# A change to a kernel

A Trainium2 kernel in raw Bass. Each change is traced through the code before it is run; then its result is given, and at the end why.

## The inputs

From the reference program:

~~~python
D_MODEL = 1024
BATCH = 1
SEQ = 512
DEPTH = 1
CHUNK = 64
MEM_LEN = 256
Q_BLOCK = 128
EPS = 1e-6
RET_HEADS = 4
RET_DK = D_MODEL // RET_HEADS
RET_DV = 2 * RET_DK
RET_THETA_BASE = 10000.0
DIFF_HEADS = 8
DIFF_DK = D_MODEL // (2 * DIFF_HEADS)
DIFF_DV = 2 * DIFF_DK
ROPE_THETA = 500000.0
ROT_DIM = DIFF_DK // 4
LAMBDA_INIT_SCALE = 0.1
MEM_HEADS = 4
MEM_DH = D_MODEL // MEM_HEADS
D_FF = 2816
N_BRANCHES = 3
RET_QK_W = RET_HEADS * RET_DK
RET_V_W = RET_HEADS * RET_DV
DIFF_QK_W = DIFF_HEADS * 2 * DIFF_DK
DIFF_V_W = DIFF_HEADS * DIFF_DV
MEM_Q_W = MEM_HEADS * MEM_DH
GATE_W = N_BRANCHES * D_MODEL
IN_SPLITS = (RET_QK_W, RET_QK_W, RET_V_W, RET_V_W, DIFF_QK_W, DIFF_QK_W, DIFF_V_W, MEM_Q_W, GATE_W)
D_IN = int(sum(IN_SPLITS))
IN_OFFSETS = tuple(int(o) for o in np.cumsum(IN_SPLITS)[:-1])
DEPTH_2 = 2
A_HEADS = 4
A_DK = 128
A_DV = 128
CONV_K = 4
B_HEADS = 4
B_DK = 128
B_DV = 128
C_HEADS = 16
C_KV_HEADS = 4
C_GROUP = C_HEADS // C_KV_HEADS
C_HD = 64
def setup_inputs(seed=0):
    out = dict(first_inputs(seed))
    for name, value in second_inputs(seed + 1).items():
        if name != "x":
            out[name + "_2"] = value
    return out
def setup_inputs(seed=0):
    import zlib
    import numpy as np
    out = dict(_drawn_inputs(seed))
    spreads = {}
    factors = {'b_gate': 8.0,
     'mem_norm': 8.0,
     'mem_q_norm': 8.0,
     'mem_k_norm': 8.0,
     'i_bias_b_2': 200.0,
     'diff_q_norm': 7.387,
     'diff_k_norm': 8.0,
     'diff_lambda_q1': 6.206,
     'diff_lambda_k1': 8.0,
     'diff_lambda_q2': 6.114,
     'diff_lambda_k2': 8.0,
     'diff_subln': 6.778,
     'ffn2_norm': 7.231,
     'sinks_c_2': 2.765}
    for name, (base, spread) in spreads.items():
        noise = np.random.default_rng([zlib.crc32(name.encode()), seed]).standard_normal(out[name].shape)
        drawn = base * np.exp(spread * noise) if base else spread * noise
        out[name] = __import__('jax').numpy.asarray(drawn.astype(out[name].dtype))
    for name, factor in factors.items():
        out[name] = (out[name] * factor).astype(out[name].dtype)
    return out
~~~

## The kernel

This version passes the check below. Parts that the changes do not touch are left out, as marked.

~~~python
from contextlib import ExitStack
import math
import numpy as np
import concourse.bass as bass
from concourse import mybir
F32 = mybir.dt.float32
F32R = mybir.dt.float32r
I32 = mybir.dt.int32
ALU = mybir.AluOpType
ACT = mybir.ActivationFunctionType
AX = mybir.AxisListType.X
T = 512
D = 1024
EPS = 1e-6
PT = 4
RR = 4
RS = 6
# ... lines 18 to 25 left out
def constants():
# ... lines 27 to 51 left out
    dm = np.zeros((128, 4, 4, 128), np.float32)
# ... lines 53 to 112 left out
VOFF = {}
NVEC = 0
for _k, _n, _ in VEC:
    VOFF[_k] = NVEC
    NVEC += _n
KNOWN = {}
class Marks:
    def __init__(self, ctx, nc, known):
        self.ctx, self.nc, self.known = ctx, nc, known
        self.sems, self.count, self.value, self.step = {}, {}, {}, 0
    def sem(self, part):
        if part not in self.sems:
            self.sems[part] = self.ctx.enter_context(self.nc.semaphore(part))
        return self.sems[part]
    def up(self, engine, name, *i, by=1):
        part = engine + "_" + name.partition("_")[0]
        self.count[part] = self.count.get(part, 0) + by
        assert (name, *i) not in self.value, (name, *i)
        self.value[name, *i] = part, self.count[part], self.step
        return self.sem(part), by
    def at(self, name, *i):
        if not self.known:
            return self.sem("any"), 1
        part, count, _ = self.known[name, *i]
        return self.sem(part), count
# ... lines 138 to 142 left out
WG, WU, WD = ("ffn1_w_gate", "ffn2_w_gate"), ("ffn1_w_up", "ffn2_w_up"), ("ffn1_w_down", "ffn2_w_down")
O_RQ, O_RK, O_RV, O_RG, O_DQ, O_DK, O_DV, O_MQ, O_G = 0, 1024, 2048, 4096, 6144, 7168, 8192, 9216, 10240
BOFF = 2056
MQS = (0, 1, 4, 2, 3, 5, 6, 7)
# ... lines 147 to 163 stand in the diff
    for h in range(4):
        if h == 0:
            p += [("r_open", k) for k in range(8)] + [("fac", "nmix"), ("r_lin", 0, 3), ("bc", "nmix"), ("r_tab",)]
# ... lines 167 to 181 left out
def plan_diff():
    wide = [x for m in range(8) for x in (("g", 0, m), ("r_out", 3, m))] + [("g", 1, m) for m in range(8)] + [("mq", m) for m in range(3)]
# ... lines 184 to 187 left out
        before = f[:2] if f[0][0] == "r_out" else f[:1]
# ... lines 189 to 221 left out
def plan_ab():
# ... lines 223 to 227 left out
    wide = {}
    def pair(a, b, fills, xs):
# ... lines 230 to 245 left out
    def ml(h, first=True):
# ... lines 247 to 276 left out
def plan_swa():
    p = [("so", k) for k in range(8)] + [("fac", "nc1"), ("sl", 1), ("bc", "nc1"), ("sq", 8), ("sq", 9), ("sq", 0), ("sq", 1)]
    p += [("sv", k) for k in range(8)] + [("sr", 8), ("sr", 9), ("sr", 0), ("sr", 1), ("ss", 0), ("ss", 1)]
    def step(n):
# ... lines 281 to 332 left out
STEPS = split(plan())
def between(a, b):
    return STEPS[STEPS.index(a):STEPS.index(b)] if b else STEPS[STEPS.index(a):]
ORDER = [
# ... lines 337 to 362 left out
    [
# ... lines 364 to 366 left out
        ("mx", 0, 1), ("mkn", 3), ("ms", 0, 2), ("mx", 0, 2), ("ms", 0, 3), ("mx", 0, 3), ("mt", 0, 0), ("ms", 1, 0), ("mx", 1, 0), ("mt", 0, 1),
        ("ms", 1, 1), ("mx", 1, 1), ("mt", 0, 2), ("ms", 1, 2), ("mt", 0, 3), ("g", 2, 0), ("mx", 1, 2), ("mo", 0), ("ms", 1, 3), ("mx", 1, 3),
        ("ms", 2, 0), ("mx", 2, 0), ("mt", 1, 0), ("mt", 1, 1), ("ms", 2, 1), ("mx", 2, 1), ("mt", 1, 2), ("ms", 2, 2), ("mx", 2, 2), ("mt", 1, 3),
        ("g", 2, 1), ("mo", 1), ("mt", 2, 0), ("ms", 2, 3), ("mx", 2, 3), ("ms", 3, 0), ("mt", 2, 1), ("mt", 2, 2), ("ms", 3, 1), ("mx", 3, 0),
        ("mx", 3, 1), ("ms", 3, 2), ("ms", 3, 3), ("mt", 2, 3), ("mx", 3, 2), ("mx", 3, 3), ("g", 2, 2),
# ... lines 372 to 378 stand in the diff
        ("m_v", 0, 3), ("m_v", 0, 4), ("m_v", 0, 5), ("m_v", 0, 1), ("c", 0, 2), ("fk", 0), ("m_v", 0, 2), ("gv", 1), ("m_v", 0, 6), ("fq", 0),
        ("m_v", 0, 7), ("c", 1, 1), ("gs",), ("n", 0), ("c", 1, 0), ("m_q", 0), ("dec", 0), ("fk", 1), ("kk", 0), ("LT", 0), ("c", 1, 2), ("fq", 1),
# ... lines 381 to 440 left out
PLAN = (between(STEPS[0], ("d_v", 0))
# ... lines 442 to 490 left out
def turns(engine):
    place = {s: n + LATE[engine][s] + math.copysign(0.5, LATE[engine][s]) if s in LATE[engine] else n for n, s in enumerate(PLAN)}
    return sorted((p, min(n, math.floor(p)), s) for n, (s, p) in enumerate(place.items()))
MUL, ADD, SUB, MAX, MIN, POW = ALU.mult, ALU.add, ALU.subtract, ALU.max, ALU.min, ALU.pow
# ... lines 495 to 498 left out
def program(nc, x_in, mem_in, p_in, pos1, pos2, lam_in, vec_in, cst_in, dm_in, wst, out, total, dry=False):
    blocks = []
    with ExitStack() as ctx:
        sb = lambda n, s, d=F32: ctx.enter_context(nc.sbuf_tensor(n, s, d))
        PS = ctx.enter_context(nc.psum_tensor("PS", [128, 8, 512], F32))
# ... lines 504 to 511 stand in the diff
        TAB = sb("TAB", [128, 4, T])
        VC = sb("VC", [128, NVEC])
# ... lines 514 to 516 left out
        RBT = sb("RBT", [128, T + 256])
        RB, RBM = RBT[:, 0:T], RBT[:, T:T + 256]
# ... lines 519 to 521 left out
        marks = Marks(ctx, nc, {} if dry else KNOWN)
        at = marks.at
# ... lines 524 to 526 left out
        vcol = lambda k, i=0: VC[:, VOFF[k] + i:VOFF[k] + i + 1]
# ... lines 528 to 530 left out
        as4 = lambda ap: ap.rearrange("p (a c) -> p a c", c=128)
        f32 = lambda ap: ap.bitcast(F32)
        x, acc, ar, tmp, tab = [(lambda i, a=a: a[:, i, :]) for a in (X, ACC, AR, TMP, TAB)]
        DM = AR[:, 16:20, :].rearrange("p a t -> p (a t)")
        memv = AR[:, 16:20, :].rearrange("p a t -> p (a t)").rearrange("p (k t) -> p k t", k=8)
        mkv = AR[:, 8:12, :].rearrange("p a t -> p (a t)").rearrange("p (k t) -> p k t", k=8)
        mem_p = lambda i: AR[:, 18 + i // 2, 256 * (i % 2):256 * (i % 2) + 256]
# ... lines 538 to 543 stand in the diff
        lv_x, lv_u = [(lambda h, n=n: half(slot(h, "X"), n)) for n in range(2)]
        lv_t = lambda h: half(slot(h, "T"), 0)
        p_sum = lambda h: ar((18, 19, 5, 14)[h])
        convs = [tuple(s[1:]) for s in PLAN if s[0] == "c"]
# ... lines 548 to 557 left out
        NORM = {"n1": ("a", 1 / D, 8, 4, 1, 1.0), "nmix": ("b", 1 / D, 8, 4, 1, 1.0), "nmem": ("c", 1 / D, 8, 2, 1, 1.0),
# ... lines 559 to 573 left out
        def nw(n):
            st, _, _, nt, ncol, _ = NORM[n]
# ... lines 576 to 594 left out
        def added(l, m):
            return ("x_ple", 1, m) if l else ("lo", "nc1", m)
        def sq(n, k):
            if n == "n1":
                return ar(k)
# ... lines 600 to 606 stand in the diff
            given[i] = turn[0]
            before, last_out[i], bank_of[label] = last_out[i], label, i
            return [before] if before else []
        def psum(*label):
            return PS[:, bank_of[label], :]
        def tensor(e):
            def up(name, *i):
                return marks.up("pe", name, *i)
            def bank(*label):
                for mark in lend(label):
                    e.wait_ge(*at(*mark))
# ... lines 618 to 640 stand in the diff
                hh, ll = (HH, HL) if opd == "H" else (AH, AL)
                for j, k in enumerate(ks):
                    w = block(name, l, rowlist[j] if rowlist else [(rows + 128 * j, 1, 128)], cols)
                    hi, lo = need(k) if need else (None, None)
                    if hi:
                        e.wait_ge(*at(*hi))
                    z = mm3(o, w, hh[:, k, 0:n], ll[:, k, 0:n], j == 0, j == len(ks) - 1, lo)
                z.then_inc(*up("mm", *done))
            def row_of(outs, k, first, last, tiles, opd, need=None, done=None, rowlist=None):
                hh, ll = (HH, HL) if opd == "H" else (AH, AL)
                for j, (o, (name, l, cols)) in enumerate(zip(outs, tiles)):
                    w = block(name, l, rowlist[k] if rowlist else [(128 * k, 1, 128)], cols)
                    hi, lo = need if need and j == 0 else (None, None)
                    if hi:
                        e.wait_ge(*at(*hi))
                    z = mm3(o, w, hh[:, k, :], ll[:, k, :], first, last, lo)
                if done:
                    z.then_inc(*up("mm", *done))
# ... lines 659 to 674 stand in the diff
                if done:
                    z.then_inc(*up("mm", *done))
            def columns(o, col, q, ind, first, nt=4):
# ... lines 678 to 693 left out
            cc = lambda c0, n=128: [(c0, 1, n)]
            opened = {}
            sel = lambda h: CST[0:4, C_ID + h:C_ID + h + 1].to_broadcast([4, 128])
            e.wait_ge(*at("warm"))
            for _ in range(WARM):
# ... lines 699 to 705 stand in the diff
                    o = bank("var", n)
                    e.wait_ge(*at("gathered_fin" if n in ("nfin", "n1") else "gathered", n, last(n)))
                    if last(n) == K - 1:
                        across(o, sq(n, 0)).then_inc(*up("mm", "fac", n))
                    else:
                        columns(o, 0, sq(n, 0), one1, True, NORM[n][3])
                        e.wait_ge(*at("square", n, K - 1))
                        columns(o, 0, sq(n, K - 1), one1, False, NORM[n][3]).then_inc(*up("mm", "fac", n))
                elif kind == "bc":
                    spread(i[0], ("rb", i[0]), ("bc", i[0]))
                elif kind == "f_open":
                    f, k = i
                    n = ("n1", "nff")[f]
                    if k == 0:
                        opened[kind] = [bank(w, f, m) for m in (0, 1) for w in ("gate", "up")]
                    tiles = [(w[f], 0, cc(128 * m)) for m in (0, 1) for w in (WG, WU)]
                    row_of(opened[kind], k, k == 0, k == 7, tiles, "H", (("hi", n, k), ("lo", n, k)), ("f_open", f) if k == 7 else None)
                elif kind == "f_extra":
# ... lines 724 to 733 stand in the diff
                    lin(("down", f, gi, m), ("x_ffn", f, gi, m), WD[f], 0, cc(128 * m), [4 * (gi % 2) + j for j in range(len(g))], "A",
                        (lambda k: (("act_hi", f, g[k % 4]), ("act_lo", f, g[k % 4]))) if m == 0 else None, rows=128 * g[0])
                elif kind == "r_open":
# ... lines 737 to 739 left out
                    tiles = [("w_in", 0, [(O_RQ, 2, 128)]), ("w_in", 0, [(O_RQ + 1, 2, 128)]), ("w_in", 0, [(O_RK, 2, 128)])]
# ... lines 741 to 807 left out
                elif kind == "d_sc":
                    h, q = i
                    nk = 128 * (q + 1)
                    for r in range(2):
                        o, lo = bank("d_exp", h, q, r), 64 * r
# ... lines 813 to 904 left out
                elif kind == "ab_open":
# ... lines 906 to 908 left out
                    tiles = [("w_in_ab_2", 0, cc(512 * j)) for j in range(3)]
# ... lines 910 to 982 left out
                elif kind == "l":
                    h, lv, part = i
                    c, T_, U_, X_ = lv_c(h), lv_t(h), lv_u(h), lv_x(h)
                    L, U = as4(slot(h, "L")), as4(slot(h, "U"))
                    lo, hi = slice(0, 64), slice(64, 128)
# ... lines 988 to 1034 left out
                elif kind == "s":
                    h, t, part = i
# ... lines 1037 to 1174 left out
                elif kind == "ss":
                    u, ip = i[0] // 2, i[0] % 2
                    kt = ar(8 + u // 4)
                    for f in range(2):
                        o, lo = bank(*(("s_sink", i[0]) if f else ("s_scaled", i[0], 0))), 64 * f
# ... lines 1180 to 1210 left out
        s_v = AR[:, 10:12, :].rearrange("p a t -> p (a t)").rearrange("p (t c) -> p t c", t=4)
        s_p = lambda n: (AR[:, 12 + 2 * (n % 4):14 + 2 * (n % 4), :] if n % 4 < 2 else ACC[:, 2 * (n % 4) - 4:2 * (n % 4) - 2, :]).rearrange(
# ... lines 1213 to 1218 stand in the diff
            def tt(o, a, b, op):
                return e.tensor_tensor(o, a, b, op)
            def ts(o, a, s1, s2, op0, op1=None):
                return e.tensor_scalar(o, a, s1, s2, op0, op1) if op1 is not None else e.tensor_scalar(o, a, s1, None, op0)
            def stt(o, a, s, b, op0, op1):
                return e.scalar_tensor_tensor(out=o, in0=a, scalar=s, in1=b, op0=op0, op1=op1)
            def sums(n):
                _, _, _, nt, nc_, _ = NORM[n]
                return psum("var", n)[:, 0:64 * nt].rearrange("p (t c) -> p t c", t=nt)[:, :, 0:nc_]
            def summed(n):
                e.wait_ge(*at("mm", "fac", n))
# ... lines 1230 to 1232 left out
            def d_added(h, j):
                o = psum(*(("d_added", h, 1) if j else ("d_wide", h))).rearrange("p (t g c) -> p t g c", t=4, g=2)
                e.wait_ge(*(at("mm", "fac", ("nd", h)) if j else at("mm", "d_across", h)))
                e.reduce_sum(nsum(("nd", h))[:, :, 2 * j:2 * j + 2], o, AX).then_inc(*up("d_added", h, j))
            def variance(n, done=None):
# ... lines 1238 to 1240 left out
                if n[0] == "nd":
# ... lines 1242 to 1245 left out
                    stt(nwt(n, 0)[:, :, 0:2], nsum(n)[:, :, 0:2], 64.0 * mult, eps_mix[:, :, 0:2], MUL, ADD).then_inc(*up("var", n))
                elif n[0] == "nq":
                    ts(nq_eps(n[1]), summed(n), 128.0 * EPS * mult, 128.0 * EPS * EPS, MUL, ADD).then_inc(*up("var", n))
                elif n[0] in ("nr", "nk") or last(n) == NORM[n][2] - 1:
                    ts(nwt(n, 0), summed(n), mult, EPS, MUL, ADD).then_inc(*up("var", n))
                elif n == "nqm":
                    e.wait_ge(*at("mm", *done))
                    ts(nwt(n, 0), sums(n), 256.0 * mult, 256.0 * EPS, MUL, ADD).then_inc(*up("var", n))
                else:
                    e.wait_ge(*at("mm", *(done or ("fac", n))))
                    ts(nwt(n, 0), sums(n), mult, EPS, MUL, ADD).then_inc(*up("var", n))
            def scaled_variance(n, eps):
# ... lines 1258 to 1260 left out
                stt(nwt(n, 0), summed(n), NORM[n][1] / post ** 2, eps, MUL, ADD).then_inc(*up("var", n))
            def low(n, k, src, w):
                e.wait_ge(*at("hi", n, k))
                stt(HL[:, k, :], src, w, f32(HH[:, k, :]), MUL, SUB).then_inc(*up("lo", n, k))
            def gather(n, k):
                e.wait_ge(*at("square", n, k))
                if k > 1:
                    e.wait_ge(*at("gathered_fin", n, k - 1))
                tt(sq(n, 0), sq(n, 0), sq(n, k), ADD).then_inc(*up("gathered_fin", n, k))
# ... lines 1270 to 1273 left out
            bc4 = lambda k: VC[:, VOFF[k]:VOFF[k] + 4].unsqueeze(1).to_broadcast([128, 4, 4])
            v4 = lambda i: SC[:, i, :].rearrange("p (t h) -> p t h", t=4)
            z2 = lambda i: Z[:, i, :].rearrange("p (a t h) -> p a t h", a=2, t=4)
            of_head = lambda i, h: v4(i)[:, :, h:h + 1].to_broadcast([128, 4, 128])
# ... lines 1278 to 1286 stand in the diff
                        e.wait_ge(*at("nfin_eps"))
                        scaled_variance(n, nwt("na", 2))
                    else:
                        variance(n)
                    if n == "nfin":
                        e.wait_ge(*at("var", n))
                        ts(nwt("na", 2), nwt(n, 0), EPS, None, MUL).then_inc(*up("nfin_eps"))
                elif kind == "bc":
                    n = i[0]
                    e.wait_ge(*at("mm", "bc", n))
                    if n == "nmem":
                        e.tensor_copy(RBM, psum("rb", n)[:, 0:256]).then_inc(*up("rb", n))
                    elif n not in ("nab", "ns0", "nco", "ns1"):
                        e.tensor_copy(RB, psum("rb", n)).then_inc(*up("rb", n))
                    if n not in ("nab", "ns0", "nco", "ns1"):
                        e.wait_ge(*at("rb", n))
                elif kind == "f_open":
                    f, k = i
                    if f == 0:
                        if k == 4:
                            e.wait_ge(*at("cst"))
# ... lines 1308 to 1322 stand in the diff
                elif kind == "f_down":
                    f, gi, m = i
                    e.wait_ge(*at("mm", "down", f, gi, m))
                    if gi:
                        e.wait_ge(*at("x_ffn", f, gi - 1, m))
                    stt(x(m), psum("x_ffn", f, gi, m), 0.5, x(m), MUL, ADD).then_inc(*up("x_ffn", f, gi, m))
                    if gi == 5 and f == 0:
                        e.wait_ge(*at("x_ffn", f, gi, m))
                        low("nmix", m, x(m), vcol("mix", m))
                    elif gi == 5:
                        if 0 < m <= last("nfin"):
                            gather("nfin", m)
                        e.wait_ge(*at("x_ffn", f, gi, m))
                        low("na", m, x(m), small("d", "fg", 8)[:, m:m + 1])
                elif kind == "tab":
# ... lines 1338 to 1345 left out
                    if j < 2 - f:
# ... lines 1347 to 1349 left out
                        ts(ar(2), ar(1), CST[:, inv:inv + 1], None, MUL).then_inc(*up("angle", f, j, 1))
                        e.wait_ge(*at("angle", f, j, 1))
                        ts(ar(3), ar(2), 1.0 / (2 * math.pi), MAGIC, MUL, ADD).then_inc(*up("angle", f, j, 2))
# ... lines 1353 to 1685 left out
                elif kind == "LT":
                    h = i[0]
                    L, o, lo, hi = as4(slot(h, "L")), as4(psum("LT", h)), slice(0, 64), slice(64, 128)
# ... lines 1689 to 1713 left out
                elif kind == "l":
                    h, lv, part = i
                    c, T_, U_, U = lv_c(h), lv_t(h), lv_u(h), as4(slot(h, "U"))
                    lo, hi = slice(0, 64), slice(64, 128)
# ... lines 1718 to 1753 left out
                elif kind == "s":
                    h, t, part = i
# ... lines 1756 to 1916 left out
                elif kind == "ss":
# ... lines 1918 to 1941 left out
                    ts(st[:, 2, :], top, -1.0, None, MUL).then_inc(*up("s_neg", n))
                    tt(s4(3), sk, t4, SUB).then_inc(*up("s_sink", n))
# ... lines 1944 to 1956 left out
                elif kind == "sc":
# ... lines 1958 to 1968 stand in the diff
            def act(o, a, f, bias=None, scale=1.0, accum=None):
                kw = {"scale": scale}
                if bias is not None:
                    kw["bias"] = bias
                if accum is not None:
                    kw["accum_out"] = accum
                return e.activation(o, a, f, **kw)
            def square(n, k, src, scale=1.0):
                nt = NORM[n][3]
                if k > 2 and n != "n1":
                    e.wait_ge(*at("gathered_fin" if n == "nfin" else "gathered", n, k - 2))
                act(sq(n, k)[:, 0:128 * nt], src, ACT.Square, scale=scale).then_inc(*up("square", n, k))
            def high(n, k, src, w):
                act(HH[:, k, :], src, ACT.Copy, scale=w).then_inc(*up("hi", n, k))
            gains = lambda i: vcol("gains", i)
            panels = 0
            e.wait_ge(*at("vec"))
            for marks.step, s, (kind, *i) in turns("scalar"):
                if kind == "f_open" and i[0] == 0:
                    k = i[1]
                    e.wait_ge(*at(f"x{k}"))
                    high("n1", k, x(k), vcol("ffn1", k))
# ... lines 1991 to 2002 stand in the diff
                    e.wait_ge(*at("act", f, m))
                    if j == 0 and gi > 1:
                        e.wait_ge(*at("mm", "down", f, gi - 2, 7))
                    elif j == 0 and f:
                        e.wait_ge(*at("mm", "wo", 7))
                    act(AH[:, 4 * (gi % 2) + j, :], tmp(2 + m % 2), ACT.Copy).then_inc(*up("act_hi", f, m))
                elif kind == "f_down" and i[1] == 5:
# ... lines 2010 to 2016 stand in the diff
                    else:
# ... lines 2018 to 2034 left out
                elif kind == "r_v" and i[1] == 7:
# ... lines 2036 to 2041 left out
                    for t in range(4):
                        act(ar(4 + t), psum("r_v", h, t), ACT.Copy, scale=nr("nmix")[:, t, 0:1]).then_inc(*up("r_v", h, t))
# ... lines 2044 to 2201 left out
                elif kind == "l" and i[1] and i[2] == 0:
                    h, lv, _ = i
# ... lines 2204 to 2339 left out
                elif kind == "sp":
                    u = i[0]
                    e.wait_ge(*at("mm", "swa_rb", u))
                    act(s_rec(u), psum("swa_rb", u), ACT.Copy).then_inc(*up("swa_rb", u))
                elif kind == "sc":
                    u = i[0]
                    e.wait_ge(*at("swa_scaled", u))
                    act(AH[:, u, :], psum("swa_lo", u), ACT.Copy).then_inc(*up("swa_hi", u))
        def gpsimd(e):
            def up(name, *i):
                return marks.up("pool", name, *i)
            def tt(o, a, b, op):
                return e.tensor_tensor(o, a, b, op)
# ... lines 2353 to 2358 left out
            def power(n):
# ... lines 2360 to 2365 left out
                else:
                    tt(w[:, 1, :], w[:, 0, :], neghalf.to_broadcast([128, nc_]), POW).then_inc(*up("factor", n))
            panels = 0
            e.wait_ge(*at("vec"))
# ... lines 2370 to 2378 stand in the diff
                elif kind in ("r_fac", "d_f", "d_t1", "fk", "zf", "m_f"):
# ... lines 2380 to 2385 stand in the diff
                    e.wait_ge(*at("act_hi", f, m))
                    tt(AL[:, k, :], tmp(2 + m % 2), f32(AH[:, k, :]), SUB).then_inc(*up("act_lo", f, m))
                elif kind == "f_down" and i[1] == 5 and 0 < i[2] <= last(("nmix", "na")[i[0]]):
# ... lines 2389 to 2399 left out
                elif kind == "r_fin":
                    h = i[0]
                    for m in range(4):
                        k = 4 * (h % 2) + m
                        e.wait_ge(*at("r_hi", h, m))
                        tt(AL[:, k, :], tmp(m), f32(AH[:, k, :]), SUB).then_inc(*up("r_lo", h, m))
# ... lines 2406 to 2410 left out
                elif kind == "d_t2":
                    h = i[0]
                    e.wait_ge(*at("do_hi", h))
                    tt(AL[:, h, :], tmp(6), f32(AH[:, h, :]), SUB).then_inc(*up("do_lo", h))
# ... lines 2415 to 2443 left out
                elif kind == "u":
# ... lines 2445 to 2447 left out
                    tt(AL[:, k, :], tmp(m % 4), f32(AH[:, k, :]), SUB).then_inc(*up("u_lo", l, m))
# ... lines 2449 to 2460 left out
                elif kind == "sx":
# ... lines 2462 to 2466 left out
                    e.tensor_copy(half(s_rec(n // 2), n % 2), st[:, 5, :].unsqueeze(2).to_broadcast([128, 4, 64])).then_inc(*up("s_rec", n))
# ... lines 2468 to 2472 left out
        def sync(e):
            def land(name, *i):
                return marks.up("dma", name, *i, by=16)
# ... lines 2476 to 2486 stand in the diff
                if k < 4:
                    panel(k)
                    panels += 1
# ... lines 2490 to 2506 stand in the diff
                elif kind == "ple":
                    l, t = i
                    pv = p_in[l].rearrange("(k p) t -> p k t", p=128)
                    if t == 0:
                        e.wait_ge(*(at("mm", "fac", ("nq", 3)) if l == 0 else at("s_roped", 7)))
                    else:
                        e.wait_ge(*at("u_lo", l, 31))
                    for k in range(2):
                        e.dma_start(tmp(2 + k), pv[:, k, :]).then_inc(*land(f"p{k}", l, t))
                elif kind == "e" and i[0] == 1:
                    m = i[1]
                    e.wait_ge(*at("x_ple", 1, m))
                    e.dma_start(ov[:, m, :], x(m)).then_inc(*land("out", m))
# ... lines 2520 to 2536 left out
    for j, (name, l, rows, cols) in enumerate(blocks):
# ... lines 2538 to 2547 left out
def _declare(bacc, npan):
# ... lines 2549 to 2554 left out
    args = [nc.dram_tensor(f"in_{k}", s, d, kind="ExternalInput").ap() for k, (s, d) in shapes.items()]
    args.append(nc.dram_tensor("out_0", (D, T), F32, kind="ExternalOutput").ap())
    return nc, args
def kernel(**inputs):
# ... lines 2559 to 2564 left out
    blocks = program(nc, *args, total=n)
    c, dm = constants()
# ... lines 2567 to 2581 left out
~~~

## The check

Each version is built for the chip and then run in the instruction-level simulator with its race detector on. The run must end, and the outputs must be finite and agree with the reference within bounds. A version can fail by a data race, a semaphore race, a deadlock, NaN or inf, wrong values, a read of memory that it has not written, or a refusal by the build. The simulator fills memory that was never written with NaN and refuses most reads of bytes that still belong to an earlier tile.

## Change 1, to the kernel above

~~~diff
--- before.py
+++ after.py
@@ -147,17 +147,31 @@
 SLOT = [dict(q=0, k=1, v=2, T=3, qd=4, L=5, at=6, U=7, X=8), dict(q=9, k=10, v=11, T=12, qd=13, L=14, at=15, U=16, X=17),
         dict(q=7, k=8, v=18, T=0, qd=1, L=2, at=6, U=3, X=4), dict(q=16, k=17, v=19, T=9, qd=10, L=11, at=15, U=12, X=13)]
 def plan_ffn(f):
-    p = [("f_open", f, k) for k in range(8)]
     n = ("n1", "nff")[f]
-    p += [("fac", n), ("f_extra", f), ("bc", n)]
+    p = [("f_open", f, k) for k in range(6)] + [("f_sum", f, 0), ("f_open", f, 6), ("f_open", f, 7)]
+    p += [("fac", n), ("f_sum", f, 1), ("f_extra", f), ("bc", n)]
+    p += [("f_up", f, 0, 0, 0), ("f_sum", f, 2), ("f_up", f, 0, 1, 1), ("f_sum", f, 3)]
     tabs = [("tab", f, j) for j in range(1 if f else 3)]
+    wide = []
     for gi, g in enumerate(GROUPS):
-        for j, m in enumerate(g):
-            p.append(("f_up", f, gi, j, m))
-            if gi and j % 2 and tabs:
-                p.append(tabs.pop(0))
+        for m in g:
+            if m == 2:
+                wide.append(("f_up", f, 1, 0, 2))
+            elif m > 2:
+                wide += [("f_pair", f, m, k) for k in range(4)]
         if gi:
-            p += [("f_down", f, gi - 1, m) for m in range(8)]
+            wide += [("f_down", f, gi - 1, m) for m in range(8)]
+    due = {}
+    for n, s in enumerate(wide):
+        p.append(s)
+        if s[0] == "f_pair" and s[3] == 3:
+            m = s[2]
+            due[n + 1] = ("f_gate", f, m)
+            due[n + 2] = ("f_up", f, (m + 2) // 4, (m - 2) % 4, m)
+        if n in due:
+            p.append(due[n])
+        if s[0] == "f_down" and s[3] == 3 and tabs:
+            p.append(tabs.pop(0))
     return p + [("f_down", f, 5, m) for m in range(8)]
 def plan_ret():
     p = []
@@ -372,7 +386,7 @@
     ],
     [
         ("f_open", 1, 0), ("f_open", 1, 1), ("wo", 7), ("f_open", 1, 2), ("f_open", 1, 3), ("f_open", 1, 4), ("fac", "nff"), ("f_open", 1, 5),
-        ("f_open", 1, 6), ("f_open", 1, 7),
+        ("f_sum", 1, 0), ("f_open", 1, 6), ("f_open", 1, 7), ("f_sum", 1, 1),
     ],
     [
         ("fac", "na"), ("ab_open", 6), ("ab_open", 7), ("ab_gl",), ("bc", "na"), ("ab_gt",), ("gv", 0), ("c", 0, 1), ("m_v", 0, 0), ("c", 0, 0),
@@ -504,8 +518,12 @@
         X = sb("X", [128, 8, T])
         HH, HL = sb("HH", [128, 8, T], F32R), sb("HL", [128, 8, T], F32R)
         AH, AL = sb("AH", [128, 8, T], F32R), sb("AL", [128, 8, T], F32R)
+        acc_at = -(-nc.sbuf_base // 32) * 32
         ACC = sb("ACC", [128, 8, T])
+        ar_at = -(-nc.sbuf_base // 32) * 32
         AR = sb("AR", [128, NSLOT, T])
+        SH = nc.alloc_sbuf_tensor_at("SH", [128, 4, 4, T // 2], F32R, offset=acc_at)
+        SL = nc.alloc_sbuf_tensor_at("SL", [128, 4, 4, T // 2], F32R, offset=ar_at + 8 * T * 4)
         RAW = sb("RAW", [128, RR, PT * 128])
         WH, WL = sb("WH", [128, RS, PT * 128], F32R), sb("WL", [128, RS, PT * 128], F32R)
         CST = sb("CST", [128, NCST])
@@ -538,6 +556,9 @@
         g_tile = lambda br, m: (tmp(0) if br == 0 else ar(6 + m) if br == 1 and m < 6 else tab(m - 6) if br == 1
                                 else tab(m) if m < 4 else tmp(m % 2))
         slot = lambda h, n: ar(SLOT[h][n])
+        two = lambda ap: ap.rearrange("p (a c) -> p a c", a=2)
+        summed_half = lambda k: AR[:, 16 + 2 * (k % 2):18 + 2 * (k % 2), :].rearrange("p a (b c) -> p (a b) c", b=2)
+        joint = AR[:, 6:8, :].rearrange("p a (b c) -> p (a b) c", b=2)
         m_value = lambda t: (tmp(4), tab(3))[t // 2][:, 256 * (t % 2):256 * (t % 2) + 256]
         half = lambda ap, n: ap[:, 256 * n:256 * n + 256].rearrange("p (t c) -> p t c", c=64)
         lv_c, lv_l = [(lambda h, n=n: half(tmp(5 + h % 2), n)) for n in range(2)]
@@ -600,7 +621,7 @@
             s, a, b = {"na": (0, 1, 2), "nmem": (6, 0, 1), "nf0": (0, 1, 2), "nf1": (0, 1, 2), "nc1": (0, 1, 2)}.get(n, (6, 4, 5))
             return tmp(s if k == 0 else (a, b)[(k - 1) % 2])
         bank_of, last_out, given, turn, lent = {}, [None] * 8, [0] * 8, [0], {}
-        started = []
+        started, stream, mixes = [], [], {}
         def lend(label):
             i = min(range(8), key=lambda b: (marks.step_of(*last_out[b]) if last_out[b] else -1, given[b]))
             turn[0] += 1
@@ -618,23 +639,46 @@
                 return PS[:, bank_of[label], :]
             def block(name, l, rows, cols):
                 i = len(blocks)
-                p, c = i // PT, (i % PT) * 128
+                new, c = i % PT == 0, (i % PT) * 128
                 blocks.append((name, l, rows, cols))
-                if i % PT == 0:
+                if new:
+                    stream.append(("whole", i // PT))
+                p = len(stream) - 1
+                if new:
                     e.wait_ge(*at("panel_hi", p))
-                return i, WH[:, p % RS, c:c + 128], WL[:, p % RS, c:c + 128]
+                return (p, new, c), WH[:, p % RS, c:c + 128], WL[:, p % RS, c:c + 128]
+            def quad(tiles, k):
+                assert len(blocks) % PT == 0
+                stream.append(("part", len(blocks) // PT))
+                stream.append(("mixed", len(blocks) // PT))
+                mixes[len(stream) - 1] = len(mixes)
+                for r in (128 * k, 128 * k + 512):
+                    for name, l, cols in reversed(tiles):
+                        blocks.append((name, l, [(r, 1, 128)], cols))
+                return len(stream) - 2
+            def mm_part(o, p, c, xh, xl, first, new=False):
+                w, lo = WH[:, p % RS, c:c + 128], WL[:, p % RS, c:c + 128]
+                if new:
+                    e.wait_ge(*at("panel_hi", p))
+                z = mm(o, w, xh, first, False)
+                if new and p:
+                    z.then_inc(*up("panel_used", p - 1))
+                mm(o, w, xl, False, False)
+                if new:
+                    e.wait_ge(*at("panel_lo", p))
+                return mm(o, lo, xh, False, True)
             def mm(o, l, r, a, z):
                 return e.matmul(o, l, r, start=a, stop=z, skip_group_check=True)
             def mm3(o, w, xh, xl, a, z, need_lo=None):
-                i, h, lo = w
+                (p, new, _), h, lo = w
                 first = mm(o, h, xh, a, False)
-                if i % PT == 0 and i:
-                    first.then_inc(*up("panel_used", i // PT - 1))
+                if new and p:
+                    first.then_inc(*up("panel_used", p - 1))
                 if need_lo:
                     e.wait_ge(*at(*need_lo))
                 mm(o, h, xl, False, False)
-                if i % PT == 0:
-                    e.wait_ge(*at("panel_lo", i // PT))
+                if new:
+                    e.wait_ge(*at("panel_lo", p))
                 return mm(o, lo, xh, False, z)
             def lin(done, label, name, l, cols, ks, opd="H", need=None, n=T, rows=0, rowlist=None):
                 o = bank(*label)[:, 0:n]
@@ -659,16 +703,15 @@
             def tok_row(outs, k, name, l, col, ncol, opd, first, last, done=None):
                 hh, ll = (HH, HL) if opd == "H" else (AH, AL)
                 ws = [block(name, l, [(128 * k, 1, 128)], [(col + 128 * j, 1, 128)]) for j in range(ncol // 128)]
-                i = ws[0][0]
-                p, c = i // PT, (i % PT) * 128
+                p, new, c = ws[0][0]
                 assert c + ncol <= PT * 128
                 wh, wl = WH[:, p % RS, c:c + ncol], WL[:, p % RS, c:c + ncol]
-                if i % PT == 0:
+                if new:
                     e.wait_ge(*at("panel_lo", p))
                 for t, o in enumerate(outs):
                     xh, xl = hh[:, k, 128 * t:128 * t + 128], ll[:, k, 128 * t:128 * t + 128]
                     a = mm(o[:, 0:ncol], xh, wh, first, False)
-                    if t == 0 and i % PT == 0 and i:
+                    if t == 0 and new and p:
                         a.then_inc(*up("panel_used", p - 1))
                     mm(o[:, 0:ncol], xh, wl, False, False)
                     z = mm(o[:, 0:ncol], xl, wh, False, last)
@@ -699,7 +742,7 @@
                 z = mm(PS[:, 7, 0:128], quarter(ar(19), 0), quarter(ar(19), 0), True, True)
             z.then_inc(*up("mm", "warm"))
             for marks.step, (kind, *i) in enumerate(PLAN):
-                started.append(-(-len(blocks) // PT))
+                started.append(len(stream))
                 if kind == "fac":
                     n = i[0]
                     K = NORM[n][2]
@@ -724,10 +767,28 @@
                     lin(("gate", i[0], 2), ("gate", i[0], 2), WG[i[0]], 0, cc(256), range(8))
                 elif kind == "f_up":
                     f, gi, j, m = i
-                    if m > 1:
-                        if m > 2:
-                            lin(("gate", f, m), ("gate", f, m), WG[f], 0, cc(128 * m), range(8))
+                    if m == 2:
                         lin(("up", f, m), ("up", f, m), WU[f], 0, cc(128 * m), range(8))
+                elif kind == "f_pair":
+                    f, m, k = i
+                    if k == 0:
+                        opened[kind] = [bank(w, f, m) for w in ("gate_sum", "up_sum", "u_two", "u_three")]
+                    if m == 3:
+                        e.wait_ge(*at("sum_lo", f, k))
+                    g, u, b, c = opened[kind]
+                    le, ri = slice(0, 256), slice(256, 512)
+                    s = lambda j: (SH[:, k, j, :], SL[:, k, j, :])
+                    h = lambda k, t: (HH[:, k, t], HL[:, k, t])
+                    p = quad([(WG[f], 0, cc(128 * m)), (WU[f], 0, cc(128 * m))], k)
+                    mm_part(b[:, le], p, 128, *h(k, le), k == 0, True)
+                    mm_part(g[:, le], p, 384, *h(k + 4, le), k == 0)
+                    mm_part(u[:, le], p, 256, *s(3), k == 0)
+                    mm_part(u[:, ri], p + 1, 0, *s(0), False, True)
+                    mm_part(c[:, le], p + 1, 128, *s(2), k == 0)
+                    mm_part(b[:, ri], p + 1, 256, *s(1), False)
+                    z = mm_part(g[:, ri], p + 1, 384, *h(k + 4, ri), False)
+                    if k == 3:
+                        z.then_inc(*up("mm", "pair", f, m))
                 elif kind == "f_down":
                     f, gi, m = i
                     g = GROUPS[gi]
@@ -1213,6 +1274,13 @@
             "p i (f c) -> p (i f) c", f=2)
         s_pt = lambda u: AR[:, 16:20, :] if u % 2 == 0 else ACC[:, 4:8, :]
         s_rec = lambda u: tmp((0, 1, 4, 6)[u % 4])
+        def starts(s):
+            n = len(stream)
+            if PLAN[s][:2] == ("f_open", 0):
+                return min(PLAN[s][2] + 3, RS)
+            return min(n, started[s + 1] - 1 + RS)
+        def mix_tile(p):
+            return tmp(4 + mixes[p] % 3)
         def vector(e):
             def up(name, *i):
                 return marks.up("dve", name, *i)
@@ -1278,9 +1346,26 @@
             trib = tri.unsqueeze(1).to_broadcast([128, 4, 128])
             idb = CST[:, C_I64:C_I64 + 64].unsqueeze(1).to_broadcast([128, 4, 64])
             row = lambda i: ACC[0:4, i, :]
+            panels, spots = 0, sorted(mixes)
+            before_mix = dict(zip(spots[3:], spots))
             e.wait_ge(*at("vec"))
             e.memset(quarter(ar(19), 0), 0.0).then_inc(*up("warm"))
-            for marks.step, _, (kind, *i) in turns("vector"):
+            for marks.step, s, (kind, *i) in turns("vector"):
+                while panels < starts(s):
+                    p = panels
+                    part, r = stream[p]
+                    if part == "mixed":
+                        b, t = RAW[:, r % RR, :], mix_tile(p)
+                        e.wait_ge(*at(f"raw{r % RR}", r))
+                        if mixes[p] > 2:
+                            e.wait_ge(*at("panel_lo", before_mix[p]))
+                        tt(as4(t[:, 0:256]), b[:, 0:128].unsqueeze(1).to_broadcast([128, 2, 128]), as4(b[:, 128:384]),
+                           SUB).then_inc(*up("mix_one", p))
+                        e.wait_ge(*at("mix_one", p))
+                        tt(t[:, 256:384], b[:, 256:384], t[:, 0:128], SUB).then_inc(*up("mix_two", p))
+                        e.wait_ge(*at("mix_two", p))
+                        tt(t[:, 384:512], b[:, 384:512], t[:, 256:384], SUB).then_inc(*up("mixed", p))
+                    panels += 1
                 if kind == "fac":
                     n = i[0]
                     if n == "na":
@@ -1308,15 +1393,52 @@
                         low("n1", k, x(k), vcol("ffn1", k))
                         if k:
                             gather("n1", k)
+                elif kind == "f_sum":
+                    f, k = i
+                    w, w4 = [vcol(("ffn1", "ffn2")[f], k + j) for j in (0, 4)]
+                    b, o = two(ar(5)), summed_half(k)
+                    x1, x2 = two(x(k)), two(x(k + 4))
+                    if k or f == 0:
+                        e.wait_ge(*(at("sum_four", f, k - 1) if k else at("gathered_fin", "n1", 5)))
+                    ts(b, x1, w, None, MUL).then_inc(*up("sum_base", f, k))
+                    if k > 1:
+                        e.wait_ge(*at("sum_lo", f, k - 2))
+                    e.wait_ge(*at("sum_base", f, k))
+                    stt(o[:, 0], x2[:, 1], w4, b[:, 1], MUL, ADD).then_inc(*up("sum_one", f, k))
+                    tt(o[:, 2], b[:, 1], b[:, 0], SUB)
+                    e.wait_ge(*at("sum_one", f, k))
+                    tt(o[:, 1], o[:, 0], b[:, 0], SUB).then_inc(*up("sum_two", f, k))
+                    e.wait_ge(*at("sum_two", f, k))
+                    stt(o[:, 3], x2[:, 0], w4, o[:, 1], MUL, SUB).then_inc(*up("sum_four", f, k))
+                elif kind == "f_gate":
+                    f, m = i
+                    q = tmp(m % 2)
+                    e.wait_ge(*at("p_one", f, m))
+                    tt(joint[:, 3], two(psum("u_two", f, m))[:, 1], joint[:, 0], ADD).then_inc(*up("u_two", f, m))
+                    e.wait_ge(*at("u_two", f, m))
+                    tt(joint[:, 2], two(psum("u_three", f, m))[:, 0], joint[:, 3], ADD).then_inc(*up("u_three", f, m))
+                    tt(joint[:, 1], two(psum("up_sum", f, m))[:, 1], joint[:, 3], ADD).then_inc(*up("u_four", f, m))
+                    e.wait_ge(*at("u_three", f, m))
+                    tt(two(q), two(psum("gate_sum", f, m)), joint[:, 0:3:2], ADD).then_inc(*up("gate_sum", f, m))
+                    e.wait_ge(*at("gate_sum", f, m))
+                    tt(q, q, RB, MUL).then_inc(*up("gate", f, m))
                 elif kind == "f_up":
                     f, gi, j, m = i
                     q, r = tmp(m % 2), tmp(2 + m % 2)
-                    e.wait_ge(*at("mm", *(("f_open", f) if m < 2 else ("gate", f, m))))
-                    tt(q, psum("gate", f, m), RB, MUL).then_inc(*up("gate", f, m))
+                    if m < 3:
+                        e.wait_ge(*at("mm", *(("f_open", f) if m < 2 else ("gate", f, m))))
+                        tt(q, psum("gate", f, m), RB, MUL).then_inc(*up("gate", f, m))
                     if m > 1:
                         e.wait_ge(*at("act_lo", f, m - 2))
+                    if m == 2:
                         e.wait_ge(*at("mm", "up", f, m))
-                    tt(r, psum("up", f, m), RB, MUL).then_inc(*up("up", f, m))
+                    if m < 3:
+                        tt(r, psum("up", f, m), RB, MUL).then_inc(*up("up", f, m))
+                    else:
+                        e.wait_ge(*at("u_four", f, m))
+                        tt(two(r), two(psum("up_sum", f, m)), joint[:, 1:3], ADD).then_inc(*up("up_sum", f, m))
+                        e.wait_ge(*at("up_sum", f, m))
+                        tt(r, r, RB, MUL).then_inc(*up("up", f, m))
                     e.wait_ge(*at("silu", f, m))
                     e.wait_ge(*at("up", f, m))
                     tt(r, q, r, MUL).then_inc(*up("act", f, m))
@@ -1958,11 +2080,6 @@
                     u = i[0]
                     e.wait_ge(*at("swa_hi", u))
                     tt(AL[:, u, :], psum("swa_lo", u), f32(AH[:, u, :]), SUB).then_inc(*up("swa_lo", u))
-        def starts(s):
-            n = -(-len(blocks) // PT)
-            if PLAN[s][:2] == ("f_open", 0):
-                return min(PLAN[s][2] + 3, RS)
-            return min(n, started[s + 1] - 1 + RS)
         def scalar(e):
             def up(name, *i):
                 return marks.up("act", name, *i)
@@ -1991,12 +2108,27 @@
                     square("n1", k, x(k))
                 while panels < starts(s):
                     p = panels
-                    e.wait_ge(*at(f"raw{p % RR}", p))
+                    part, r = stream[p]
+                    if part == "mixed":
+                        e.wait_ge(*at("mixed", p))
+                    else:
+                        e.wait_ge(*at(f"raw{r % RR}", r))
                     if p >= RS:
                         e.wait_ge(*at("panel_used", p - RS))
-                    act(WH[:, p % RS, :], RAW[:, p % RR, :], ACT.Copy).then_inc(*up("panel_hi", p))
+                    c = 128 if part == "part" else 0
+                    act(WH[:, p % RS, c:], mix_tile(p) if part == "mixed" else RAW[:, r % RR, c:], ACT.Copy).then_inc(*up("panel_hi", p))
                     panels += 1
-                if kind == "f_up":
+                if kind == "f_sum":
+                    f, k = i
+                    e.wait_ge(*at("sum_four", f, k))
+                    act(SH[:, k], summed_half(k), ACT.Copy).then_inc(*up("sum_hi", f, k))
+                elif kind == "f_gate":
+                    f, m = i
+                    e.wait_ge(*at("mm", "pair", f, m))
+                    if m > 3:
+                        e.wait_ge(*at("gate_sum", f, m - 1))
+                    act(joint[:, 0], two(psum("u_two", f, m))[:, 0], ACT.Copy).then_inc(*up("p_one", f, m))
+                elif kind == "f_up":
                     f, gi, j, m = i
                     e.wait_ge(*at("gate", f, m))
                     act(tmp(m % 2), tmp(m % 2), ACT.Silu).then_inc(*up("silu", f, m))
@@ -2010,7 +2142,7 @@
                     f, gi, m = i
                     e.wait_ge(*at("x_ffn", f, gi, m))
                     if m == 0:
-                        e.wait_ge(*at("mm", "up", f, 21))
+                        e.wait_ge(*at("mm", "pair", f, 21))
                     if f == 0:
                         high("nmix", m, x(m), vcol("mix", m))
                         square("nmix", m, x(m))
@@ -2370,9 +2502,11 @@
             for marks.step, s, (kind, *i) in turns("gpsimd"):
                 while panels < starts(s):
                     p = panels
-                    h = WH[:, p % RS, :]
+                    part, r = stream[p]
+                    c = 128 if part == "part" else 0
+                    h = WH[:, p % RS, c:]
                     e.wait_ge(*at("panel_hi", p))
-                    tt(WL[:, p % RS, :], RAW[:, p % RR, :], f32(h), SUB).then_inc(*up("panel_lo", p))
+                    tt(WL[:, p % RS, c:], mix_tile(p) if part == "mixed" else RAW[:, r % RR, c:], f32(h), SUB).then_inc(*up("panel_lo", p))
                     panels += 1
                 if kind == "fac":
                     power(i[0])
@@ -2380,6 +2514,10 @@
                     power(({"r_fac": "nr", "d_f": "nd", "d_t1": "nt", "fk": "nk", "zf": "no", "m_f": "nml"}[kind], i[0]))
                 elif kind in ("nqm", "nkm"):
                     power(kind)
+                elif kind == "f_sum":
+                    f, k = i
+                    e.wait_ge(*at("sum_hi", f, k))
+                    tt(SL[:, k], summed_half(k), f32(SH[:, k]), SUB).then_inc(*up("sum_lo", f, k))
                 elif kind == "f_up":
                     f, gi, j, m = i
                     k = 4 * (gi % 2) + j
@@ -2476,11 +2614,15 @@
             xv = x_in.rearrange("(k p) t -> p k t", p=128)
             ov = out.rearrange("(k p) t -> p k t", p=128)
             n = -(-len(blocks) // PT)
+            spot = [p for p, (part, _) in enumerate(stream) if part != "mixed"]
             panels = 0
-            def panel(p):
-                if p >= RR:
-                    e.wait_ge(*at("panel_lo", p - RR))
-                e.dma_start(RAW[:, p % RR, :], wst[p]).then_inc(*land(f"raw{p % RR}", p))
+            def panel(r):
+                if r >= RR:
+                    p = spot[r - RR]
+                    e.wait_ge(*at("panel_lo", p))
+                    if stream[p][0] == "part":
+                        e.wait_ge(*at("mixed", p + 1))
+                e.dma_start(RAW[:, r % RR, :], wst[r]).then_inc(*land(f"raw{r % RR}", r))
             e.dma_start(VC[:, :], vec_in).then_inc(*land("vec"))
             for k in range(8):
                 e.dma_start(x(k), xv[:, k, :]).then_inc(*land(f"x{k}"))
@@ -2490,17 +2632,18 @@
             e.dma_start(CST[:, :], cst_in).then_inc(*land("cst"))
             for s, (kind, *i) in enumerate(PLAN):
                 marks.step = s
-                while panels < min(n, started[s + 1] + RS + 2):
+                while panels < n and spot[panels] < started[s + 1] + RS + 2:
                     panel(panels)
                     panels += 1
                 if kind == "f_up" and i[3] == 2:
                     f = i[0]
-                    if f:
-                        e.wait_ge(*at("mm", "ms", 3, 3))
+                    e.wait_ge(*(at("mm", "ms", 3, 3) if f else at("mm", "fac", "n1")))
                     e.dma_start(ar(0).bitcast(I32), (pos1, pos2)[f]).then_inc(*land("pos", f))
                     if f == 0:
                         e.dma_start(ar(4)[:, 0:256], lam_in).then_inc(*land("lamq"))
-                        e.dma_start(DM, dm_in).then_inc(*land("dm"))
+                if kind == "f_gate" and i == [0, 5]:
+                    e.wait_ge(*at("sum_lo", 0, 3))
+                    e.dma_start(DM, dm_in).then_inc(*land("dm"))
                 elif kind == "mload":
                     e.wait_ge(*at("mm", "d_turn", 7, 3))
                     e.dma_start(memv, mem_in.rearrange("(k p) t -> p k t", p=128)).then_inc(*land("memx"))
~~~

### Trace

1. The hunks, in order.
- `plan_ffn` splits gate/up work for m>=3 into `f_pair`, `f_gate`, `f_up`, and adds `f_sum`.
- ORDER gains `f_sum` 1,0 and 1,1.
- SH overlays ACC and SL overlays AR from slot 8.
- `summed_half` is ar(16..19), `joint` is ar(6..7).
- PE gains `stream`, `quad` and `mm_part`; panel numbers become stream positions.
- `starts` moves up; `mix_tile` is tmp(4..6).
- DVE gains the mix loop, `f_sum`, `f_gate` and a new `f_up`.
- ACT and Pool follow the stream.
- Two waits become `pair f 21`; DMA tracks raw panels and delays DM.

2. Algebra. Tokens left/right and contraction k/k+4 give A11, A12 (left) and A21, A22 (right). `o[:,0]` = A22+A21 = S1. `o[:,2]` = A21-A11 = -S3. `o[:,1]` = S1-A11 = S2. `o[:,3]` = A12-S2 = S4. A quad panel holds up_k (B12), gate_k (B11), up_k+4 (B22), gate_k+4 (B21) at columns 0, 128, 256, 384. The mix gives B12-B11 = T1, B12-B22 = -T3, B22-T1 = T2, B21-T2 = -T4.

3. Products: b left P1, g left P2, u left P3, u right P5, c left (-S3)(-T3) = P7, b right P6, g right -P4. Then joint3 = P1+P6, joint2 = joint3+P7, joint1 = joint3+P5. Gate is P2+P1 left and -P4+joint2 right. Up is P3+joint1 left and P5+joint2 right. All four are the Winograd results, and `joint[:, 0:3:2]` picks 0 and 2 as needed.

4. Could a start flag wipe the other half of a bank? The Trainium skill's PSUM page says `first_mm` clears the whole bank's bits. At k=0, b, g and u each start on the left before their right half is first written with False. The right then overwrites, and k=1..3 accumulate. No later start touches those banks. It closes.

5. Footprints. SH is 4*4*256*4 = 16384 bytes, exactly ACC's eight 2 KiB slots. SL is the same size from slot 8, so ar(8..15). `summed_half` is 16,17 or 18,19; base is ar(5); joint is ar(6),(7). None overlap. Net SBUF growth is none by intent, since both tensors are placed by offset.

6. FFN 0 aliases. n1 squares live in ar(0..7). `f_sum` 0,0 waits `gathered_fin n1 5` before writing ar(5). ar(16),(17) have no earlier user. ar(19), read by the warm matmul, is rewritten in `f_sum` 0,1 after DVE's `mm fac n1`. pos now waits `mm fac n1`, so ar(0) is free. DM waits `sum_lo 0 3` before filling ar(16..19).

7. `f_sum` on DVE: is `tt(o[:, 2], ...)` without an increment exposed? It follows the `sum_base` wait. ACT waits `sum_four`, a later instruction on the same queue, and the Trainium skill's PSUM page calls the VectorE queue strict FIFO. `sum_one`, `sum_two` and `sum_four` cover the dependent reads. For k=2, `sum_lo f 0` precedes reuse of the halves. ar(5) is reused only after `sum_four` of k-1.

8. FFN 1 aliases. `f_sum` 1,0 follows wo 7 in the plan. wo consumed AH/AL, which derive from the mixed results, and the memory attention's PE reads precede it. x(0), x(4) were finished for `f_open`. Lines for those stages are partly left out; nothing printed contradicts the order.

9. Stream counts. Leaving out the two places of `wo` 7, which falls between `f_open` 1,1 and 1,2, `f_open` gives base+0..7, gate 2 gives +8,+9, up 2 gives +10,+11, first quad is part +12 and mixed +13. At `f_sum` 1,1, started is base+8 and the limit base+13, so no mix yet. At `f_extra`, started[s+1] is base+10, limit base+15, so mix +13 runs after DVE's `mm fac nff`, which frees the square tiles tmp(4..6). The FFN 0 squares do not use them.

10. Does `f_sum` 0,0 stall the panels? started[s+1] = 6 gives limit 11. Panel 10 waits `panel_used 4`, fired by panel 5's first matmul in `f_open` 0,5; its hi and lo come from earlier turns on ACT and DVE. raw 10 waits `panel_lo 6`, whose hi ACT has already issued. No cycle.

11. RAW and tmp reuse in the middle. A quad uses one raw panel for two stream places. `panel(r)` waits `panel_lo` of spot[r-4], and `mixed` of p+1 when it is a part, so both readers finish. A mix waits `panel_lo` of the mix three earlier before rewriting its tile. The part copy covers columns 128..511 and PE reads only 128, 256, 384. `panel_used` is incremented at p-1 for both new entries.

12. Gate and up. `p_one` waits `pair` and, for m>3, `gate_sum m-1`, the last reader of joint0. DVE waits `p_one` before reading the same bank, so ACT and DVE never meet there. `u_three` covers joint2, `u_four` covers joint1. `f_up` m comes two steps after the pair, before the `f_gate` of m+1. SiLU waits `gate`, and r waits `act_lo m-2`.

13. Banks. A pair takes four. At pair m+1 k=0, pair m's four are still held, but those of m-1 are released by `gate_sum`, `up_sum`, `u_two`, `u_three`. The u_two release follows `p_one`. Four remain, so PE does not wait on its own later work.

14. End. m=21 is `pair` with gate and up falling after down 4,1 and 4,2 at the latest. HH is rewritten at `f_down` f,5,0 after `pair f 21`. nmix squares in tmp(4..6) come after that wait too, when every mix has been read. Quad alignment holds at FFN 0: 32+8+8 blocks, then 16 and 32 per down group. FFN 1's start count is in left-out lines. DM's `if` followed by `elif mload` changes no other branch.

15. Weighing. Algebra, flags, aliases and panel flow all close. The riskiest new access is the mix reading RAW beside the next DMA; `at("mixed", p + 1)` closes it. Remaining doubt lies in the unprinted table and mix steps that may use ar(5..15) or tmp(4..6), and in the placement call. The forecast is a pass.

Verdict before the run: it passes the check (chance of passing: 77 in 100).

### Result

The version passed the check. It also gave the right result on a Trainium2 chip.

## Why change 1 passed

A near version failed with a data race:

~~~text
RaceCondition: Single-core race (core 0)
WRITE(AR) without proper synchronization with prior op READ(AR) which is PE instruction #111, but this WRITE is only synchronized with PE instructions through #87. The current op is SDMA packets on HWDGE queue of SP (qSPDynamicHW) engines 0,1,2,3,4,5,6,7,8,9,10,11,12,13,14,15 (#26 on engine 0).
Prior Instruction I-198 :  PE Matmult wait:S[dve_gathered]>=7 out=[dt.float32@PS_set+2048:[[4096, 128], [1, 128]]] in=[dt.float32@CST_set:[[1224, 128], [1, 128]], dt.float32@AR_set:[[10240, 128], [1, 128]]] start_tensor_calc=True stop_tensor_calc=True is_transpose=True tile_size=(128, 128) tile_position=(0, 0) 
[cut]
~~~

From that version to this one:

~~~diff
--- before.py
+++ after.py
@@ -2638,6 +2638,5 @@
                 if kind == "f_up" and i[3] == 2:
                     f = i[0]
-                    if f:
-                        e.wait_ge(*at("mm", "ms", 3, 3))
+                    e.wait_ge(*(at("mm", "ms", 3, 3) if f else at("mm", "fac", "n1")))
                     e.dma_start(ar(0).bitcast(I32), (pos1, pos2)[f]).then_inc(*land("pos", f))
                     if f == 0:
~~~

The easiest place to break is the position load into `ar(0)`. In FFN 0, `ar(0)` holds the gathered n1 squares, which the `fac` matmul reads. The near version guarded that load only for `f` = 1.

In the old kernel the panel queue ordered it. At `f_up` 2 the limit was 12 + 8 = 20, so raw 19 waited for `panel_lo` 15, hence `panel_used` 9, fired by panel 10 after `fac`.

A quad now uses two stream places per raw panel. The same limit reaches only raw 15 (place 18), which waits for `panel_lo` 11. That rests on `panel_used` 5, fired by the first matmul of panel 6, inside `f_open` and before `fac`.

The message fits. It names an AR write by the SP queue, an unordered AR read by a PE matmul waiting for `dve_gathered` >= 7 (seven n1 gathers), and coverage only through #87. From panel 6's first matmul to the `fac` matmul is 2 × 12 = 24, and 111 - 87 = 24.

The present line waits on `at("mm", "fac", "n1")`, attached to the last of the four `fac` transposes, of which that reader is the first. The deciding rule, that a write must be ordered after the last read, comes from the message. The near version on a chip: not run.

The trace in hindsight. The forecast was right. Step 6 closed the real risk: "pos now waits `mm fac n1`, so ar(0) is free". It did not see that the new stream numbering had removed the old protection, and step 15 ranked the RAW mix as riskiest instead.

False steps: step 1, "Two waits become `pair f 21`": the diff changes one. Step 14, "after down 4,1 and 4,2 at the latest": `due[n + 1]` and `due[n + 2]` place them after down 4,0 and 4,1.

Step 8 rested on left-out lines, and step 14 left FFN 1's start count open. The pass settles these for this build, along with step 15's doubts about unprinted tmp and AR users and the placement call.

To carry over. When a change renumbers or splits entries of a prefetch stream, recount which earlier matmul each DMA on that queue is ordered behind, since a buffer load without its own wait may have relied on the old count.
